# A change to a kernel

A Trainium2 kernel in Tile. Each change is traced through the code before it is run; then its result is given, and at the end why.

## The inputs

From the reference program:

~~~python
D_MODEL = 1024
BATCH = 1
SEQ = 512
DEPTH = 1
N_HEADS = 8
HEAD_DIM = 64
V_DIM = 2 * HEAD_DIM
QK_WIDTH = N_HEADS * 2 * HEAD_DIM
ATTN_WIDTH = N_HEADS * V_DIM
LRU_WIDTH = D_MODEL
LRU_BLOCKS = 8
LRU_BLOCK = LRU_WIDTH // LRU_BLOCKS
CONV_WIDTH = 4
LRU_C = 8.0
D_FF = 4 * D_MODEL
N_BUCKETS = 32
MAX_DISTANCE = 128
Q_BLOCK = 128
EPS = 1e-6
IN_WIDTH = 3 * QK_WIDTH // 2 * 0 + QK_WIDTH + QK_WIDTH + ATTN_WIDTH + 2 * LRU_WIDTH + 2 * D_MODEL
N_NSA_HEADS = 8
N_NSA_KV = 2
NSA_GROUP = N_NSA_HEADS // N_NSA_KV
N_FOX_HEADS = 8
D_NSA = N_NSA_HEADS * HEAD_DIM
D_FOX = N_FOX_HEADS * HEAD_DIM
D_MIX = D_NSA + D_FOX
D_KV = N_NSA_KV * HEAD_DIM
D_PROJ = D_NSA + 6 * D_KV + 3 * N_NSA_HEADS + 3 * D_FOX + N_FOX_HEADS
CMP_BLOCK = 32
CMP_STRIDE = 16
CMP_HIDDEN = 128
SEL_BLOCK = 64
SEL_TOPK = 16
WINDOW = 512
N_EXPERTS = 32
TOP_K = 4
D_FF_2 = D_MODEL
SWIGLU_LIMIT = 7.0
SWIGLU_ALPHA = 1.702
PLE_DIM = 256
NEG = -1e30
FORCED_SCORE = 1e9
_drawn_inputs = setup_inputs
def setup_inputs(seed=0):
    out = dict(first_inputs(seed))
    for name, value in second_inputs(seed + 1).items():
        if name != "x":
            out[name + "_2"] = value
    return out
def setup_inputs(seed=0):
    import zlib
    import numpy as np
    out = dict(_drawn_inputs(seed))
    spreads = {}
    factors = {'lambda_q1': 130.727,
     'b_rg_a': 8.0,
     'b_rg_x': 8.0,
     'ln1_2': 2.77,
     'pe_cmp_k_2': 5.148,
     'gn_nsa_2': 12.923,
     'gn_fox_2': 12.805,
     'b_router_2': 14.208,
     'b_up_2': 37.777,
     'b_down_2': 116.098,
     'ln_ple_2': 200.0,
     'ln_f_2': 22.443,
     'pe_cmp_v_2': 4.031,
     'ln2_2': 4.626}
    for name, (base, spread) in spreads.items():
        noise = np.random.default_rng([zlib.crc32(name.encode()), seed]).standard_normal(out[name].shape)
        drawn = base * np.exp(spread * noise) if base else spread * noise
        out[name] = __import__('jax').numpy.asarray(drawn.astype(out[name].dtype))
    for name, factor in factors.items():
        out[name] = (out[name] * factor).astype(out[name].dtype)
    return out
~~~

## The kernel

This version passes the check below. Parts that the changes do not touch are left out, as marked.

~~~python
import math
from contextlib import ExitStack
from functools import partial
import numpy as np
import concourse.bass as bass
import concourse.tile as tile
from concourse import mybir
from concourse.bass import ds
F32 = mybir.dt.float32
F32R = mybir.dt.float32r
BF = mybir.dt.bfloat16
I32 = mybir.dt.int32
U32 = mybir.dt.uint32
AF = mybir.ActivationFunctionType
OP = mybir.AluOpType
AX = mybir.AxisListType
# ... lines 17 to 21 left out
S, D, TB, KC = 512, 1024, 4, 8
NE, TT = 32, 128
GELU_C = 0.7978845608028654
CST = {"ident": (0, 128), "flip": (128, 128), "before": (256, 128), "ones": (384, 128),
# ... lines 26 to 28 left out
def constants():
    c = np.zeros((128, CSTW), np.float32)
    def put(name, a):
        o, n = CST[name]
        c[:, o:o + n] = np.asarray(a, np.float32).reshape(128, n)
# ... lines 34 to 62 left out
    oh = np.zeros((33, 640), np.float32)
# ... lines 64 to 69 left out
def chunks(w, cols=256):
    k, n = w.shape
    return np.ascontiguousarray(w.reshape(k // 128, 128, n // cols, cols).transpose(2, 1, 0, 3))
def lay_out(inp):
# ... lines 74 to 92 left out
    o["w_down"] = np.concatenate([chunks(a["w_down"][0][q * 1024:(q + 1) * 1024]) for q in range(4)])
    o["relb"] = np.concatenate([a["rel_bias"], np.ones((1, 8), np.float32)])
# ... lines 95 to 99 left out
    cols = [r(kc, 128), r(vc, 128), r(ks, 128), r(kw, 128)] + qn
    for j in range(4):
        cols += [r(qf + 128 * j, 128), r(kf + 128 * j, 128)]
    cols += [r(vs, 128), r(vw, 128), r(vf, 512)]
    o["w_in2"] = chunks(w2[:, np.concatenate(cols)])
    gf = np.zeros((D, 64), np.float32)
# ... lines 106 to 112 left out
    o["pe_c"] = np.concatenate([pair(a["pe_cmp_k_2"][0]), pair(a["pe_cmp_v_2"][0])], 2)
    o["w_out2"] = chunks(a["w_out_2"][0])
    o["w_r"] = chunks(a["w_router_2"][0], 32)[0]
    o["ln2c"] = rows8(a["ln2_2"][0])
    o["b_r"] = a["b_router_2"]
    o["w_up2"] = np.ascontiguousarray(
# ... lines 119 to 125 stand in the diff
    return {k: np.ascontiguousarray(v) for k, v in o.items()}
class K:
    def __init__(self, ctx, tc, a, out, dbg=None):
        self.ctx, self.tc, self.nc, self.a, self.out, self.dbg = ctx, tc, tc.nc, a, out, dbg
    def tap(self, name, ap):
        if self.dbg and name in self.dbg:
            self.nc.sync.dma_start(self.dbg[name], ap)
    def setup(self):
        tc, nc, ctx = self.tc, self.nc, self.ctx
        self.cp = ctx.enter_context(tc.tile_pool(name="cp", bufs=1))
        self.wp = ctx.enter_context(tc.tile_pool(name="wp", bufs=2))
        self.sm = ctx.enter_context(tc.tile_pool(name="sm", bufs=4))
        self.psum = ctx.enter_context(tc.tile_pool(name="ps", bufs=2, space=PSUM))
        self.dr = ctx.enter_context(tc.tile_pool(name="dr", bufs=1, space=DRAM))
        self.c = {}
        for n in ("ident", "nhalf", "flip", "ones"):
            o, w = CST[n]
            t = self.cp.tile([128, w], F32, name="c_" + n)
            nc.scalar.dma_start(t, self.a["cst"][:, o:o + w])
            self.c[n] = t
        self.ident = self.c["ident"]
        self.bigs = ExitStack()
        self.big = self.bigs.enter_context(tc.tile_pool(name="big", bufs=1, side="right"))
    def const(self, pool, n):
        o, w = CST[n]
        t = pool.tile([128, w], F32, name="c_" + n)
        self.nc.scalar.dma_start(t, self.a["cst"][:, o:o + w])
        return t
    def pm(self, name, *dims):
        t = self.psum.tile([128, 512], F32, name=name)[:, :math.prod(dims)]
        if len(dims) == 1:
            return t
        ax = "abcd"[:len(dims)]
        return t.rearrange(f"p ({' '.join(ax)}) -> p {' '.join(ax)}", **dict(zip(ax, dims)))
    def load_w(self, src, to=None):
        nc = self.nc
        raw = self.wp.tile([128, 8, 256], F32, name="raw")
        nc.sync.dma_start(raw, src)
        wh, wl = to or [self.wp.tile([128, 8, 256], F32R, name=n) for n in ("wh", "wl")]
        nc.scalar.activation(wh, raw, AF.Copy)
        nc.vector.tensor_tensor(wl, raw, wh.bitcast(F32), op=OP.subtract)
        return wh, wl
    def rstd(self, ss, width):
        n = ss.shape[1]
        m = self.sm.tile([128, n], F32, name=f"rm{n}")
        self.nc.vector.tensor_scalar(m, ss, 1.0 / width, EPS, op0=OP.mult, op1=OP.add)
        r = self.sm.tile([128, n], F32, name=f"rs{n}")
        self.nc.gpsimd.tensor_tensor(r, m, self.c["nhalf"][:, :n], op=OP.pow)
        return r
    def split(self, hi, lo, src, scale=None):
        nc = self.nc
        if scale is None:
            nc.scalar.activation(hi, src, AF.Copy)
            nc.vector.tensor_tensor(lo, src, hi.bitcast(F32), op=OP.subtract)
        else:
            nc.scalar.activation(hi, src, AF.Copy, scale=scale)
            nc.vector.scalar_tensor_tensor(lo, src, scale, hi.bitcast(F32), op0=OP.mult, op1=OP.subtract)
    def load_4(self, src, extra):
        e = [self.big.tile([128, 2, 8, 256], F32R, name=n) for n in extra]
        return [self.load_w(src[j], (e[j - 2][:, 0], e[j - 2][:, 1]) if j > 1 else None) for j in range(4)]
    def add_rows(self, ws, tb, act, j):
        p = self.pm("mm" if j % 2 else "lg", 256)
        self.n_mode(ws[j], tb, act, p)
        c = slice(j * 256, j * 256 + 256)
        self.nc.vector.tensor_tensor(self.x[:, tb, c], self.x[:, tb, c], p, op=OP.add)
# ... lines 191 to 194 left out
    def t_mode(self, w, m, act, ps, width=128, half=None):
        wh, wl = w
# ... lines 197 to 201 left out
    def n_mode(self, w, tb, act, ps, kc=KC):
        wh, wl = w
        ah, al = act
        c = slice(tb * 128, tb * 128 + 128)
        self.mm3(ps, [x for k in range(kc) for x in
                      ((ah[:, k, c], wh[:, k]), (ah[:, k, c], wl[:, k]), (al[:, k, c], wh[:, k]))])
    def gain(self, pool, i, bufs=1, queue=None):
# ... lines 209 to 212 left out
    def norm_rows(self, x, g, h, tb, segs=1):
        nc = self.nc
        ss = self.sm.tile([128, segs], F32, name="ss")
        w = D // segs
        for s in range(segs):
            c = slice(s * w, s * w + w)
            nc.scalar.activation(h[:, c], x[:, tb, c], AF.Square, accum_out=ss[:, s:s + 1])
        r = self.rstd(ss, w)
        for s in range(segs):
            c = slice(s * w, s * w + w)
            nc.vector.scalar_tensor_tensor(h[:, c], x[:, tb, c], r[:, s:s + 1], g[:, c], op0=OP.mult, op1=OP.mult)
        return r
# ... lines 225 to 247 left out
    def bt(self, n):
        return self.big.tile([128, KC, S], F32R, name=n)
    def xrows(self):
        return self.big.tile([128, TB, D], F32, name="b0")
    def block1(self):
        tc, nc, a = self.tc, self.nc, self.a
        hT = self.bt("b0"), self.bt("b1")
        self.rows, self.vs = {}, {}
        with tc.tile_pool(name="t0", bufs=1) as t0:
# ... lines 257 to 262 left out
                h = t0.tile([128, D], F32, name="hrow", bufs=2)
# ... lines 264 to 266 left out
        with tc.tile_pool(name="tn", bufs=2) as tn:
            self.tn = tn
            with tc.tile_pool(name="tr", bufs=2) as t1:
# ... lines 270 to 273 left out
            with tc.tile_pool(name="ta", bufs=2) as t1:
                self.attention1(t1, hT)
            with tc.tile_pool(name="tm", bufs=1) as tm:
# ... lines 277 to 283 left out
    def bias_table(self, t0):
# ... lines 285 to 295 left out
        oh = t0.tile([33, 640], F32, name="oh", bufs=1)
# ... lines 297 to 305 left out
        ws = [self.load_w(a["w_in"][j])]
# ... lines 307 to 333 left out
        rows, vs, heads = self.rows, self.vs, {}
# ... lines 335 to 350 left out
            bias = t1.tile([128, S], F32, name="bias")
# ... lines 352 to 354 left out
        late = []
# ... lines 356 to 372 left out
        for _ in fill:
# ... lines 374 to 387 left out
        pr = t0.tile([128, 64], F32, name="lprod", bufs=1)
# ... lines 389 to 397 left out
        q, k, bias = head
# ... lines 399 to 423 left out
        at = t1.tile([128, 4, 128], F32, name="at")
# ... lines 425 to 435 left out
        ss = self.sm.tile([128, TB], F32, name="ss4")
        nc.vector.tensor_reduce(ss, o, axis=AX.X, op=OP.add)
# ... lines 438 to 441 left out
        for tb in range(TB):
            nc.tensor.transpose(pt[:, tb], o[:, tb], self.ident)
        self.split(attn[0][:, h], attn[1][:, h], pt.rearrange("p t q -> p (t q)"), scale=gs[:, 2:3])
    def rnn(self, t1, hT):
        nc, a = self.nc, self.a
        rc = self.cp.tile([128, 8, 8], F32, name="rnn_c")
# ... lines 448 to 461 left out
        for j in range(4):
            wx = self.load_w(a["w_in"][12 + j])
            wg = self.load_w(a["w_in"][16 + j])
            for m in range(2):
# ... lines 466 to 475 left out
                for g in range(2):
                    pg = self.pm("lg", S)
# ... lines 478 to 502 left out
    def merge_part(self, j, hT):
        nc, a = self.nc, self.a
        part = self.part_a, self.part_r = self.row().rearrange("p (m t) -> p m t", m=2), [self.column(j % 2) for _ in range(2)]
# ... lines 506 to 515 left out
    def merge1(self, tm, hT):
# ... lines 517 to 533 left out
        for tb in range(TB):
            nc.scalar.dma_start(self.x[:, tb], a["x"][tb * 128:(tb + 1) * 128, :])
        ws = self.load_4(a["w_out"], ("b4", "b5"))
        self.h2 = self.bt("b2"), self.bt("b3")
        for tb in range(TB):
# ... lines 539 to 544 left out
    def mlp1(self, tm):
        nc, a = self.nc, self.a
        g = self.gain(tm, 2)
        for q in range(4):
            up = (self.bt("b4"), self.bt("b5")) if q % 2 == 0 else [tm.tile([128, KC, S], F32R, name=f"mg{i}") for i in range(2)]
            for c in range(4):
# ... lines 551 to 556 left out
                for m in range(2):
# ... lines 558 to 560 left out
                    nc.scalar.activation(r, ps[m], AF.Relu)
                    nc.vector.tensor_mul(r, r, r)
                    self.split(up[0][:, 2 * c + m], up[1][:, 2 * c + m], r)
            wd = a["w_down"][4 * q:4 * q + 4]
            if q < 3:
                for c in range(4):
                    w = self.load_w(wd[c])
                    for tb in range(TB):
                        p = self.pm("mm", 256)
                        self.n_mode(w, tb, up, p)
                        cc = slice(c * 256, c * 256 + 256)
                        nc.vector.tensor_tensor(self.x[:, tb, cc], self.x[:, tb, cc], p, op=OP.add)
                continue
            ws = self.load_4(wd, ("b4", "b5"))
            self.u = self.bt("b2"), self.bt("b3")
            for tb in range(TB):
                for j in range(4):
                    self.add_rows(ws, tb, up, j)
                h = self.row()
                self.norm_rows(self.x, g, h, tb)
                self.to_t(h, tb, *self.u)
    def block2(self):
        tc, a = self.tc, self.a
        self.acc = self.dr.tile([S + TT, D], F32, name="acc")
        self.xs = self.dr.tile([S + TT, D], F32, name="xs")
        with tc.tile_pool(name="t6", bufs=1) as t6:
            mix = self.attention2(t6, self.u)
        self.rts = ExitStack()
        self.rt = self.rts.enter_context(tc.tile_pool(name="rt", bufs=1))
        with tc.tile_pool(name="t7", bufs=1) as t7:
# ... lines 591 to 600 stand in the diff
        nc, a, tc = self.nc, self.a, self.tc
        self.o = o = self.big.tile([128, TB, D], F32, name="b1")
        qks = self.big.tile([128, 6, S], F32, name="b4")
        qn, ksw = [qks[:, i] for i in range(4)], [qks[:, 4 + i] for i in range(2)]
        vvn = self.big.tile([128, TB * D], F32, name="b5")
        vv = vvn[:, 0:TB * 768].rearrange("p (t c) -> p t c", t=TB)
        neg8 = vvn[:8, TB * 768:]
        f0, _ = CST["neg8"]
        nc.scalar.dma_start(neg8, a["cst"][:8, f0:f0 + 1024])
        dist = self.const(t6, "dist")
        qsc = self.const(t6, "qscale")
        off = [0, 128, 384, 768]
        late, heads = [], {}
        def v_chunk(i):
            w = self.load_w(a["w_in2"][8 + i])
            for t2 in range(2):
                p = self.pm("mm", 2, 256)
                for k in range(2):
                    self.n_mode(w, 2 * t2 + k, u, p[:, k])
                    if k == 0:
                        yield
                nc.scalar.activation(vv[:, 2 * t2:2 * t2 + 2, i * 256:i * 256 + 256], p, AF.Copy)
                yield
        def columns(i, done):
            w = self.load_w(a["w_in2"][i])
            for m in range(2):
                p = self.pm("mm", S)
                for half in range(2):
                    self.t_mode(w, m, u, p, half=half)
                    if half == 0:
                        yield
                done(m, p)
                yield
# ... lines 634 to 662 left out
            h = tx.tile([128, D], F32, name="hrow", bufs=2)
# ... lines 664 to 675 left out
        with tc.tile_pool(name="tf", bufs=1) as tf:
            run(v_chunk(1))
            with tc.tile_pool(name="tg", bufs=1) as tg:
# ... lines 679 to 682 left out
            def dense():
                yield from fox_qk(1)
                with tc.tile_pool(name="tk", bufs=1) as tk:
                    pkv = {}
                    yield from columns(0, pkv.__setitem__)
                    two = [fox_qk(2), self.compress(t6, tk, pkv, heads)]
# ... lines 689 to 713 left out
        with tc.tile_pool(name="tc", bufs=1) as tcp:
            self.compressed(t6, tcp, qn, *heads["c"], gate)
        with tc.tile_pool(name="tx", bufs=1) as tx:
            g = self.gain(tx, 6)
            mix = self.bt("b2"), self.bt("b3")
# ... lines 719 to 736 left out
    def map_block(self, tp, qb, q, k, bias, slope, s, pv, v, done, act=0, bank="lg"):
        nc = self.nc
        n = (qb + 1) * 128
        lg = self.pm(bank, S)
# ... lines 741 to 750 left out
        at = tp.tile([128, 4, 128], F32, name="at", bufs=3)
# ... lines 752 to 760 left out
    def gates(self, t6, tg, u):
# ... lines 762 to 764 left out
        wh = tg.tile([128, KC, 64], F32R, name="gfh")
        wl = tg.tile([128, KC, 64], F32R, name="gfl")
# ... lines 767 to 772 left out
        for tb in range(TB):
# ... lines 774 to 785 left out
        for tb in range(TB):
            nc.tensor.transpose(pc[:8, tb], z[:, tb], self.ident)
        ct = t6.tile([8, S], F32, name="ct")
        nc.vector.tensor_tensor_scan(ct, self.c["ones"][:8, 0:1].to_broadcast([8, S]), pc[:8].rearrange("p t q -> p (t q)"), 0.0, OP.mult, OP.add)
        pq = self.pm("tr", 4, 128)
        for tb in range(TB):
# ... lines 792 to 795 left out
    def compress(self, t6, tk, pkv, heads):
# ... lines 797 to 804 left out
        for i, p in sorted(pkv.items()):
            e = tk.tile([128, 16, 2, 31], F32, name="kve")
            for g in range(2):
                for par in range(2):
                    src = p[g * 64:g * 64 + 64, par:S]
                    src = bass.AP(tensor=src.tensor, offset=src.offset, ap=[list(src.ap[0]), [2, 16], [16, 31]])
                    rows = slice(par * 64, par * 64 + 64)
# ... lines 812 to 828 left out
            po = self.pm("lg", S)
# ... lines 830 to 848 left out
    def compressed(self, t6, tc, qn, kc, vc, gate):
# ... lines 850 to 855 left out
        for t2 in range(2):
# ... lines 857 to 861 left out
            lg = self.pm("lg", 2, 4, 2, 32)
            for u in range(2):
                qb = 2 * t2 + u
                for j in range(4):
                    nc.tensor.matmul(lg[:, u, j], qn[j][:, qb * 128:qb * 128 + 128], kc, start=True, stop=True)
            st = tc.tile([128, 16, 32], F32, name="cst")
            sv = st.rearrange("p (u j g) c -> p u j (g c)", u=2, j=4)
            for j in range(4):
                nc.vector.scalar_tensor_tensor(sv[:, :, j], lg[:, :, j].rearrange("p u g c -> p u (g c)"), 2.0 ** -(j + 1),
                                               cb[:, :, j].rearrange("p u g c -> p u (g c)"), op0=OP.mult, op1=OP.add)
            m = self.sm.tile([128, 16], F32, name="cmax")
            nc.vector.tensor_reduce(m, st, axis=AX.X, op=OP.max)
            nc.vector.tensor_tensor(st, st, m[:, :, None].to_broadcast([128, 16, 32]), op=OP.subtract)
            nc.scalar.activation(st, st, AF.Exp)
            s = self.sm.tile([128, 2, 4, 2], F32, name="csum")
            nc.vector.tensor_reduce(s.rearrange("p u j g -> p (u j g)"), st, axis=AX.X, op=OP.add)
# ... lines 878 to 884 left out
            for u in range(2):
                sv = st.rearrange("p (u j g) c -> p u g j c", u=2, j=4)
                rv = s.rearrange("p u j g -> p u g j")
                nc.vector.tensor_tensor(pn[:, u], sv[:, u], rv[:, u, :, :, None].to_broadcast([128, 2, 4, 32]), op=OP.mult)
            pt = self.pm("tr", 4, 128)
            for u in range(2):
                for g in range(2):
                    nc.tensor.transpose(pt[:, 2 * u + g], pn[:, u, g].rearrange("p j c -> p (j c)"), self.ident)
            at = t6.tile([128, 4, 128], F32, name="at", bufs=3)
            nc.scalar.activation(at, pt, AF.Copy)
            for u in range(2):
                po = self.pm("lg", 512)
                for g in range(2):
                    nc.tensor.matmul(po[:, g * 256:g * 256 + 256], at[:, 2 * u + g], vc[g].rearrange("p r d -> p (r d)"),
# ... lines 899 to 907 stand in the diff
        with self.tc.issue_after(self.written.ins):
            for n in range(2, 4):
                self.fetch(n)
    def fetch(self, n, queue=None):
        if n < NE * 12:
            name, _, i = self.ORDER[n % 12]
            src = self.a[name][n // 12, i]
        elif n < NE * 12 + 5:
            i = n - NE * 12
            src = (self.a["w_pg"][i - 1] if i else self.a["w_ple"]).rearrange("p k f -> p (k f)")
        else:
# ... lines 919 to 926 stand in the diff
        with ExitStack() as es:
            mp = es.enter_context(tc.tile_pool(name="mp", bufs=1))
            m = self.m = {}
            m["mm"] = [self.pm(n, 512) for n in ("mm", "mm", "lg", "lg")]
            m["bb"] = [self.pm("pv", 512) for i in range(2)]
            m["tr"] = [self.pm("tr", 4, 128) for i in range(2)]
# ... lines 933 to 940 stand in the diff
            h = mp.tile([128, 2, KC, 128], F32R, name="h")
            m["h"] = h[:, 0], h[:, 1]
            xb = mp.tile([128, 2, KC, 128], F32R, name="xb")
            m["xb"] = xb[:, 0], xb[:, 1]
            b5 = self.big.tile([128, 4, D], F32, name="b5")
            m["xg"] = [mp.tile([128, D], F32, name="xg"), b5[:, 0]]
            for i, n in enumerate(("y", "act", "actb")):
# ... lines 948 to 975 stand in the diff
                with tc.If((flags[e // 16] >> (e % 16)) & 1) as cmp:
# ... lines 977 to 984 stand in the diff
                    self.far(er, it)
        self.rts.close()
    def slot_tiles(self, mp, n):
        return {"q": mp.tile([128, 4, 6], F32, name=n + "q"), "f": mp.tile([128, 4], F32, name=n + "f"),
                "idx": mp.tile([128, 4, 1], I32, name=n + "i"), "w": mp.tile([128, 4], F32, name=n + "w")}
    def tr(self):
# ... lines 991 to 997 stand in the diff
    def scatter(self, y, sl, i):
        self.nc.gpsimd.indirect_dma_start(out=self.acc[:],
                                          out_offset=bass.IndirectOffsetOnAxis(ap=sl["idx"][:, i], axis=0), in_=y,
                                          in_offset=None, compute_op=OP.add)
    def flip(self, rows, to, h):
        p = self.tr()
        for k in range(4):
            self.nc.tensor.transpose(p[:, k], rows[:, (4 * h + k) * 128:(4 * h + k + 1) * 128], self.ident)
        self.split(to[0][:, 4 * h:4 * h + 4], to[1][:, 4 * h:4 * h + 4], p)
    def part(self, p, x, i, pair, one):
        nc = self.nc
        name, c, _ = self.ORDER[i]
# ... lines 1010 to 1030 stand in the diff
        if i < 8:
            return mm[(s + i // 2) % 4]
        return mm[(s + i % 2) % 4]
    def finish(self, e):
        nc, m = self.nc, self.m
        sl, i = m["sl"][e // 4 % 2], e % 4
        for c in range(2):
            nc.scalar.activation(m["y"][0][:, 512 * c:512 * c + 512], self.bank(e, 8 + c), AF.Copy, scale=sl["w"][:, i:i + 1])
        self.scatter(m["y"][0], sl, i)
    def expert(self, e, two):
        nc, m = self.nc, self.m
        one = m["one"][e % 2]
        x = m["x"][e % 2]
        sb = m["sl"][2]
        bb = m["bb"]
        if two:
            po = m["pos"]
            nc.vector.tensor_scalar(po, self.posm[:, :, e:e + 1], -128.0, None, op0=OP.add)
# ... lines 1049 to 1055 stand in the diff
            if i == 7:
                for h in range(2):
# ... lines 1058 to 1072 stand in the diff
                self.select(e + 1)
            if i in (3, 7):
                c = i // 4
                self.swiglu(self.bank(e, i - 3), self.bank(e, i - 1), m["act"][0][:, 512 * c:512 * c + 512])
            if i in (5, 9):
# ... lines 1078 to 1088 stand in the diff
            self.scatter(m["actb"][0], sb, 0)
    def far(self, er, it):
        nc, m, a = self.nc, self.m, self.a
        sb, jb, po, rw, one = m["sl"][2], m["jb"], m["pos"], m["rw"], m["one"][0]
# ... lines 1093 to 1099 stand in the diff
            self.flip(m["xg"][0], m["x"][0], h)
        keep = {(NE * 12 + i) % self.RAW for i in range(5)}
        free = [r for i, r in enumerate(self.raws) if i not in keep]
        for i in range(12):
# ... lines 1104 to 1111 stand in the diff
                self.flip(m["act"][0], m["h"], c)
        for c in range(2):
            nc.scalar.activation(m["y"][0][:, 512 * c:512 * c + 512], self.bank(0, 8 + c), AF.Copy, scale=sb["w"][:, 0:1])
        self.scatter(m["y"][0], sb, 0)
    def route_constants(self, t7):
        nc, a, rt = self.nc, self.a, self.rt
        self.iotab = rt.tile([128, 128], BF, name="iotab")
# ... lines 1119 to 1128 stand in the diff
        nc.scalar.dma_start(self.wr, a["w_r"])
        gc = t7.tile([128, KC], F32, name="gcol")
        nc.scalar.dma_start(gc, a["ln2c"])
        nc.vector.tensor_tensor(self.wr, self.wr, gc[:, :, None].to_broadcast([128, KC, NE]), op=OP.mult)
        self.br = t7.tile([128, NE], F32, name="br")
        s = a["b_r"]
        nc.scalar.dma_start(self.br, bass.AP(tensor=s.tensor, offset=s.offset, ap=[[0, 128], [1, NE]]))
        self.rc = {n: self.const(t7, n) for n in ("iota", "col", "before")}
        nc.vector.tensor_copy(self.iotab, self.rc["iota"])
        z = t7.tile([128, KC, 128], F32, name="xrT", bufs=2).rearrange("p k f -> p (k f)")
        nc.vector.memset(z, 0.0)
        nc.gpsimd.dma_start(self.xs[S:], z)
        nc.gpsimd.dma_start(self.acc[S:], z)
        nc.vector.tensor_copy(self.rw[:, :, :, 0], self.rc["col"][:, 0:1, None].to_broadcast([128, TB, NE]))
        for tb in range(TB):
# ... lines 1144 to 1158 stand in the diff
        xT = t7.tile([128, KC, 128], F32, name="xrT", bufs=2)
        def turn(q):
            p = self.pm("tr", 4, 128)
# ... lines 1162 to 1183 stand in the diff
        nc.vector.max_index(i8, v8, lg)
        nc.vector.tensor_copy(idf, i8)
        a4, a4w, wd, w4, sw = sm("a4", [4, NE]), sm("a4w", [4, NE]), sm("wd", [NE]), sm("w4", [4]), sm("sw", [1])
        msk, sofar = sm("msk", [NE]), self.sofar
        nc.vector.tensor_tensor(a4, self.rc["iota"][:, None, 0:NE].to_broadcast([128, 4, NE]),
                                idf[:, 0:4, None].to_broadcast([128, 4, NE]), op=OP.is_equal)
        nc.vector.tensor_reduce(msk, a4.rearrange("p j e -> p e j"), axis=AX.X, op=OP.add)
        p = self.pm("mm", NE)
# ... lines 1192 to 1237 stand in the diff
        for i in range(n):
            self.noh += 1
            oh = m["oh"][self.noh % 2]
# ... lines 1241 to 1255 stand in the diff
            tp = es.enter_context(tc.tile_pool(name="tp", bufs=1))
            pt = tp.tile([128, 2, S], F32, name="pt")
            nc.scalar.dma_start(pt, a["p_t"])
            g = self.gain(tp, 4, 2)
            g2 = self.gain(tp, 5, 2)
            ph = tp.tile([128, 2, S], F32R, name="pth")
# ... lines 1262 to 1280 stand in the diff
            self.tap("h5", x)
            row = lambda: tp.tile([128, D], F32, name="hrow", bufs=4)
            h = [row() for tb in range(TB)]
            for tb in range(TB):
                self.norm_rows(x, g, h[tb], tb)
            self.to_t(h[0], 0, *hT)
            for tb in range(TB):
                for j in range(4):
                    c = slice(256 * j, 256 * j + 256)
                    p = self.pm("mm" if j % 2 else "lg", 256)
                    self.n_mode(ws[j], tb, hT, p)
                    sg = tp.tile([128, 256], F32, name="psg", bufs=3)
                    nc.scalar.activation(sg, p, AF.Sigmoid)
                    nc.vector.tensor_mul(sg, sg, ple[:, tb, c])
                    nc.vector.tensor_tensor(x[:, tb, c], x[:, tb, c], sg, op=OP.add)
# ... lines 1296 to 1298 left out
                self.norm_rows(x, g2, y, tb)
# ... lines 1300 to 1324 left out
~~~

## The check

Each version is built for the chip and then run in the instruction-level simulator with its race detector on. The run must end, and the outputs must be finite and agree with the reference within bounds. A version can fail by a data race, a semaphore race, a deadlock, NaN or inf, wrong values, a read of memory that it has not written, or a refusal by the build. The simulator fills memory that was never written with NaN and refuses most reads of bytes that still belong to an earlier tile. Tile gives a tile its slot at its first write; tiles of one tag take their slots in the order in which the code first writes them, while other ready work may be reordered; a deadlock over slots is found when the kernel is built.

## Change 1, to the kernel above

~~~diff
--- before.py
+++ after.py
@@ -119,7 +119,8 @@
         a["w_up_2"][0].reshape(NE, 2, 4, 128, 2, 2, 512).transpose(0, 5, 4, 1, 3, 2, 6)).reshape(NE, 8, 128, 2048)
     o["w_dn2"] = np.ascontiguousarray(
         a["w_down_2"][0].reshape(NE, 2, 4, 128, 2, 512).transpose(0, 4, 1, 3, 2, 5)).reshape(NE, 4, 128, 2048)
-    o["b_ud"] = np.concatenate([a["b_up_2"][0], a["b_down_2"][0]], 1)
+    o["b_up"] = a["b_up_2"][0]
+    o["b_dn"] = a["b_down_2"][0]
     o["p_t"] = np.ascontiguousarray(a["p_2"][0, 0].T.reshape(2, 128, 512).transpose(1, 0, 2))
     o["w_ple"] = chunks(a["w_ple_2"][0], 1024)[0]
     o["w_pg"] = chunks(a["w_ple_gate_2"][0])
@@ -591,10 +592,14 @@
             g2 = self.gain(t7, 3)
             ws = self.load_4(a["w_out2"], ("b4", "b5"))
             self.route_constants(t7)
+            for tb in range(2):
+                for j in range(2):
+                    self.add_rows(ws, tb, mix, j)
             blocks = [self.route(t7, tb, g2, ws, mix) for tb in range(TB)]
             for i in range(TB + 2):
-                for b in blocks[max(i - 2, 0):i + 1][::-1]:
+                for b in blocks[max(i - 4, 0):i + 1][::-1]:
                     next(b, None)
+            self.late = blocks
             self.moe_weights()
         self.tap("x4", self.x)
     def attention2(self, t6, u):
@@ -899,9 +904,9 @@
                                      start=True, stop=True)
                 nc.scalar.activation(self.o[:, 2 * t2 + u, 0:512], po, AF.Copy)
     ORDER = [("w_up2", c, i) for c in range(8) for i in (c,)] + [("w_dn2", 0, 0), ("w_dn2", 1, 2), ("w_dn2", 0, 1), ("w_dn2", 1, 3)]
-    RAW = 7
+    RAW, PAIRS = 9, 3
     def moe_weights(self):
-        b = [self.big.tile([128, 2, 2048], F32, name=n) for n in ("b1", "b2", "b3")]
+        b = [self.big.tile([128, 2, 2048], F32, name=n) for n in ("b1", "b2", "b3", "b0")]
         self.raws = [t[:, i] for t in b for i in range(2)]
         for n in range(2):
             self.fetch(n)
@@ -919,8 +924,8 @@
             return
         (queue or self.nc.sync).dma_start(self.raws[n % self.RAW], src)
     def unfold(self, n):
-        if n < NE * 12:
-            wh, wl = self.pairs[n % 4]
+        if n < NE * 12 + 3:
+            wh, wl = self.pairs[n % self.PAIRS]
             self.split(wh, wl, self.raws[n % self.RAW])
     def moe(self):
         tc, nc, a = self.tc, self.nc, self.a
@@ -933,8 +938,7 @@
             self.ntr = 0
             self.raws.append(mp.tile([128, 2048], F32, name="raw"))
             w = lambda n: self.wp.tile([128, 2048], F32R, name=n)
-            b0 = self.big.tile([128, 2, 2048], F32R, name="b0")
-            self.pairs = [(w("wh"), w("wl")), (w("wh"), w("wl")), (w("raw"), w("raw")), (b0[:, 0], b0[:, 1])]
+            self.pairs = [(w("wh"), w("wl")), (w("wh"), w("wl")), (w("raw"), w("raw"))]
             b4 = self.big.tile([128, 4, KC, 128], F32R, name="b4")
             m["x"] = [(b4[:, 0], b4[:, 1]), (b4[:, 2], b4[:, 3])]
             self.b4 = b4
@@ -948,28 +952,33 @@
                 m[n] = [b5[:, 1 + i]]
             for n in ("g", "sg", "lin"):
                 m[n] = mp.tile([128, 512], F32, name=n)
-            m["one"] = [mp.tile([64, 128], F32R, name=f"one{i}") for i in range(2)]
+            m["one"] = [mp.tile([128, 128], F32R, name=f"one{i}") for i in range(2)]
             m["oh"] = [mp.tile([128, TB, 128], BF, name=f"oh{i}") for i in range(2)]
+            m["seven"] = mp.tile([128, 2], F32, name="seven")
+            for i, v in enumerate((7.0, float(np.float32(1.702) * np.float32(7.0)))):
+                nc.vector.memset(m["seven"][:, i:i + 1], v)
             self.noh = 0
             m["sl"] = [self.slot_tiles(mp, f"s{i}") for i in range(3)]
             m["jb"] = mp.tile([128, 1], F32, name="jb")
             m["pos"] = mp.tile([128, TB, 1], F32, name="farpos")
             m["rw"] = mp.tile([128, TB, 1, 6], BF, name="farrw")
-            put = lambda i, n: self.slots(m["sl"][0], self.posm[:, :, i:i + n], self.rw[:, :, i:i + n], i)
-            put(0, 1)
+            m["rc"] = {n: self.const(mp, n) for n in ("iota8", "ecode", "jcode")}
+            m["rk"] = mp.tile([128, 64], F32, name="rk")
+            self.slots(m["sl"][0], self.posm[:, :, 0:1], self.rw[:, :, 0:1], only=3)
             first = self.gather(m["xg"][0], m["sl"][0], 0)
-            for n in range(2):
-                self.unfold(n)
             with tc.issue_after(first.ins):
                 for n in range(4, self.RAW + 2):
+                    if n >= self.RAW:
+                        self.unfold(n - self.RAW)
                     self.fetch(n, nc.gpsimd)
-            self.select(0)
-            put(1, 3)
-            self.overflow(mp, m["g"], m["lin"])
+            self.overflow(mp)
+            while self.late:
+                self.late = [b for b in self.late if next(b, 0) != 0]
             flags = [nc.values_load(self.ovi[0:1, 17 + i:18 + i], min_val=0, max_val=65535,
                                     skip_runtime_bounds_check_because="sixteen bits") for i in range(2)]
             nfar = nc.values_load(self.ovi[0:1, 16:17], min_val=0, max_val=8,
                                   skip_runtime_bounds_check_because="at most 8 tiles of 128 beyond 256 rows of an expert")
+            self.select(0)
             for h in range(2):
                 self.flip(m["xg"][0], m["x"][0], h)
             for e in range(NE):
@@ -977,8 +986,10 @@
                     self.expert(e, True)
                 with cmp.Else():
                     self.expert(e, False)
+            self.unfold(NE * 12 + 2)
             self.finish(NE - 1)
             with tc.If(nfar > 0):
+                self.beyond()
                 with tc.For_i(0, nfar, 1) as it:
                     er = nc.values_load(self.ovi[0:1, ds(it, 1)], engines=(mybir.EngineType.SP, mybir.EngineType.DVE),
                                         min_val=0, max_val=NE - 1, skip_runtime_bounds_check_because="an expert's number")
@@ -991,7 +1002,7 @@
         self.ntr += 1
         return self.m["tr"][self.ntr % 2]
     def select(self, e):
-        self.nc.vector.tensor_copy(self.m["one"][e % 2], self.eye2[:, e:e + 1].to_broadcast([64, 128]))
+        self.nc.vector.tensor_copy(self.m["one"][e % 2], self.eye2[:, e:e + 1].to_broadcast([128, 128]))
     def gather(self, to, sl, i):
         return self.nc.gpsimd.indirect_dma_start(out=to, out_offset=None, in_=self.xs[:],
                                                  in_offset=bass.IndirectOffsetOnAxis(ap=sl["idx"][:, i], axis=0))
@@ -1010,21 +1021,23 @@
         if name == "w_up2":
             kh, col = c % 2, D * (c // 2 % 2) + 512 * (c // 4)
         else:
-            kh, col = (i - 8) // 2, 2 * D + 512 * c
-        if kh == 0:
-            nc.tensor.matmul(p, one, self.bud[:, col:col + 512], start=True, stop=False)
+            kh = (i - 8) // 2
+        up = name == "w_up2"
+        if up and kh == 0:
+            r = slice(64 * (col // D), 64 * (col // D) + 64)
+            nc.tensor.matmul(p, one[r], self.bup[r, col % D:col % D + 512], start=True, stop=False)
         wh, wl = [t.rearrange("p (k f) -> p k f", k=4) for t in pair]
         for k in range(4):
             kk = 4 * kh + k
-            nc.tensor.matmul(p, x[0][:, kk], wh[:, k], start=False, stop=False)
+            nc.tensor.matmul(p, x[0][:, kk], wh[:, k], start=not up and kk == 0, stop=False)
             nc.tensor.matmul(p, x[0][:, kk], wl[:, k], start=False, stop=False)
             nc.tensor.matmul(p, x[1][:, kk], wh[:, k], start=False, stop=(kk == KC - 1))
     def swiglu(self, pg, pl, act):
         nc, m = self.nc, self.m
-        nc.vector.tensor_scalar(m["g"], pg, 7.0, None, op0=OP.min)
-        nc.scalar.activation(m["sg"], m["g"], AF.Sigmoid, scale=1.702)
+        nc.scalar.activation(m["sg"], pg, AF.Relu, scale=-1.0, bias=m["seven"][:, 0:1])
+        nc.scalar.activation(m["sg"], m["sg"], AF.Sigmoid, scale=-1.702, bias=m["seven"][:, 1:2])
+        nc.vector.scalar_tensor_tensor(m["g"], pg, 7.0, m["sg"], op0=OP.min, op1=OP.mult)
         nc.vector.tensor_scalar(m["lin"], pl, -7.0, 7.0, op0=OP.max, op1=OP.min)
-        nc.vector.tensor_tensor(m["g"], m["g"], m["sg"], op=OP.mult)
         nc.vector.scalar_tensor_tensor(act, m["lin"], 1.0, m["g"], op0=OP.add, op1=OP.mult)
     def bank(self, e, i):
         mm, s = self.m["mm"], 2 * (e % 2)
@@ -1049,7 +1062,7 @@
             self.slots(sb, po, self.rw[:, :, e:e + 1])
             self.gather(m["actb"][0], sb, 0)
         def second(i):
-            self.part(bb[i // 2 % 2] if i < 8 else bb[i % 2], m["xb"], i, self.pairs[(e * 12 + i) % 4], one)
+            self.part(bb[i // 2 % 2] if i < 8 else bb[i % 2], m["xb"], i, self.pairs[(e * 12 + i) % self.PAIRS], one)
             if i in (3, 7):
                 c = i // 4
                 self.swiglu(bb[0], bb[1], m["actb"][0][:, 512 * c:512 * c + 512])
@@ -1058,15 +1071,15 @@
                     self.flip(m["actb"][0], m["xb"], h)
         for i in range(12):
             n = e * 12 + i
-            if two and i > 1:
-                second(i - 2)
+            if two and i > 0:
+                second(i - 1)
             self.unfold(n + 2)
             self.fetch(n + 2 + self.RAW)
-            self.part(self.bank(e, i), x if i < 8 else m["h"], i, self.pairs[n % 4], one)
+            self.part(self.bank(e, i), x if i < 8 else m["h"], i, self.pairs[n % self.PAIRS], one)
             if i == 0 and e:
                 self.finish(e - 1)
-            if i == 1 and e % 4 == 3 and e + 1 < NE:
-                g = slice(e + 1, e + 5)
+            if i == 1 and (e == 0 or e % 4 == 3 and e + 1 < NE):
+                g = slice(e + 1, e + 5) if e else slice(0, 4)
                 self.slots(m["sl"][(e + 1) // 4 % 2], self.posm[:, :, g], self.rw[:, :, g])
             if i == 2 and e + 1 < NE:
                 self.gather(m["xg"][(e + 1) % 2], m["sl"][(e + 1) // 4 % 2], (e + 1) % 4)
@@ -1078,11 +1091,10 @@
                 self.flip(m["act"][0], m["h"], i // 8)
             if i in (6, 8) and e + 1 < NE:
                 self.flip(m["xg"][(e + 1) % 2], m["x"][(e + 1) % 2], (i - 6) // 2)
-            if two and i == 1:
+            if two and i == 0:
                 for h in range(2):
                     self.flip(m["actb"][0], m["xb"], h)
         if two:
-            second(10)
             second(11)
             for c in range(2):
                 nc.scalar.activation(m["actb"][0][:, 512 * c:512 * c + 512], bb[c], AF.Copy, scale=sb["w"][:, 0:1])
@@ -1093,7 +1105,7 @@
         nc.vector.tensor_copy(jb, self.ovf[:, ds(it + 8, 1)])
         nc.vector.tensor_scalar(po, self.posm[:, :, ds(er, 1)], jb, None, op0=OP.subtract)
         nc.vector.tensor_copy(rw, self.rw[:, :, ds(er, 1), :])
-        nc.vector.tensor_copy(one, self.eye2[:, ds(er, 1)].to_broadcast([64, 128]))
+        nc.vector.tensor_copy(one, self.eye2[:, ds(er, 1)].to_broadcast([128, 128]))
         self.slots(sb, po, rw)
         self.gather(m["xg"][0], sb, 0)
         for h in range(2):
@@ -1104,8 +1116,8 @@
             name, _, k = self.ORDER[i]
             raw = free[i % len(free)]
             nc.sync.dma_start(raw, a[name][ds(er, 1), k].rearrange("a p f -> p (a f)"))
-            self.split(*self.pairs[i % 4], raw)
-            self.part(self.bank(0, i), m["x"][0] if i < 8 else m["h"], i, self.pairs[i % 4], one)
+            self.split(*self.pairs[i % self.PAIRS], raw)
+            self.part(self.bank(0, i), m["x"][0] if i < 8 else m["h"], i, self.pairs[i % self.PAIRS], one)
             if i in (3, 7):
                 c = i // 4
                 self.swiglu(self.bank(0, i - 3), self.bank(0, i - 1), m["act"][0][:, 512 * c:512 * c + 512])
@@ -1119,10 +1131,10 @@
         self.posm = rt.tile([128, TB, NE], F32, name="posm")
         self.rw = rt.tile([128, TB, NE, 6], BF, name="rwt")
         self.slotc = self.const(rt, "slot")
-        self.eye2 = rt.tile([64, 32], F32, name="eye2")
-        o, _ = CST["eye2"]
-        nc.scalar.dma_start(self.eye2, a["cst"][:64, o:o + 32])
-        self.bud = rt.tile([64, 3 * D], F32R, name="bud")
+        self.eye2 = self.const(rt, "eye2")
+        self.bup = rt.tile([128, D], F32R, name="bup")
+        self.bdn = rt.tile([96, D], F32R, name="bdn")
+        self.w3 = rt.tile([128, TB, 3, NE], F32R, name="w3")
         self.ovf = rt.tile([128, 19], F32, name="ovf")
         self.ovi = rt.tile([128, 19], I32, name="ovi")
         self.wr = t7.tile([128, KC, NE], F32, name="wr")
@@ -1144,15 +1156,17 @@
             nc.vector.memset(self.rw[:, tb, :, 1], float(tb * 128))
         nc.vector.memset(self.rw[:, :, :, 2], 1.0)
         self.sofar = rt.tile([128, TB, NE], F32, name="sofar")
-        for i in range(3):
-            b = t7.tile([64, D], F32, name="braw")
-            for h in range(2):
-                nc.scalar.dma_start(b[32 * h:32 * h + 32], a["b_ud"][:, i * D:(i + 1) * D])
-            c = slice(i * D, (i + 1) * D)
-            nc.scalar.activation(self.bud[:, c], b, AF.Copy)
+        for to, name, cols in ((self.bup, "b_up", (0, 0, D, D)), (self.bdn, "b_dn", (0, 0, 0))):
+            n = 32 * len(cols)
+            b = t7.tile([128, D], F32, name="braw")
+            for i, c in enumerate(cols):
+                nc.scalar.dma_start(b[32 * i:32 * i + 32], a[name][:, c:c + D])
+            nc.scalar.activation(to, b[:n], AF.Copy)
             t = t7.tile([128, KC, 128], F32, name="xrT", bufs=2).rearrange("p k f -> p (k f)")
-            nc.vector.tensor_copy(t[32:64], self.bud.bitcast(F32)[32:64, c])
-            nc.vector.tensor_tensor(self.bud[32:64, c], b[32:64], t[32:64], op=OP.subtract)
+            for i in (1, 3) if n == 128 else (2,):
+                r = slice(32 * i, 32 * i + 32)
+                nc.vector.tensor_copy(t[r], to.bitcast(F32)[r])
+                nc.vector.tensor_tensor(to[r], b[r], t[r], op=OP.subtract)
     def route(self, t7, tb, g, ws, mix):
         nc, a, x = self.nc, self.a, self.x
         rows = slice(tb * 128, tb * 128 + 128)
@@ -1162,22 +1176,28 @@
             for k in range(4):
                 nc.tensor.transpose(p[:, k], x[:, tb, (4 * q + k) * 128:(4 * q + k + 1) * 128], self.ident)
             nc.scalar.activation(xT[:, 4 * q:4 * q + 4], p, AF.Copy)
+        h = t7.tile([128, D], F32, name="hrow", bufs=2)
+        ss = self.sm.tile([128, 4], F32, name="ss4")
         for j in range(4):
-            self.add_rows(ws, tb, mix, j)
+            if tb > 1 or j > 1:
+                self.add_rows(ws, tb, mix, j)
+            c = slice(j * 256, j * 256 + 256)
+            nc.scalar.activation(h[:, c], x[:, tb, c], AF.Square, accum_out=ss[:, j:j + 1])
             if j == 2:
                 turn(0)
         turn(1)
-        nc.scalar.dma_start(self.acc[rows, :], x[:, tb])
-        h = t7.tile([128, D], F32, name="hrow", bufs=2)
-        r = self.norm_rows(x, g, h, tb)
-        self.written = nc.sync.dma_start(self.xs[rows, :], h)
+        s1 = self.sm.tile([128, 1], F32, name="ss1")
+        nc.vector.tensor_reduce(s1, ss, axis=AX.X, op=OP.add)
+        r = self.rstd(s1, D)
         yield
         p = self.pm("mm", NE)
         for k in range(KC):
             nc.tensor.matmul(p, xT[:, k], self.wr[:, k], start=(k == 0), stop=(k == KC - 1))
-        sm = lambda n, shape, dt=F32: t7.tile([128, *shape], dt, name=n)
+        sm = lambda n, shape, dt=F32: self.rt.tile([128, *shape], dt, name=n)
         lg = sm("rlg", [NE])
         nc.vector.scalar_tensor_tensor(lg, p, r, self.br, op0=OP.mult, op1=OP.add)
+        nc.vector.scalar_tensor_tensor(h, x[:, tb], r, g, op0=OP.mult, op1=OP.mult)
+        self.written = nc.sync.dma_start(self.xs[rows, :], h)
         yield
         v8, i8, idf = sm("v8", [8]), sm("i8", [8], U32), sm("idf", [8])
         nc.vector.max(v8, lg)
@@ -1192,46 +1212,68 @@
         if tb:
             nc.tensor.matmul(p, self.c["ones"], sofar[:, tb - 1], start=True, stop=False)
         nc.tensor.matmul(p, self.rc["before"], msk, start=(tb == 0), stop=True)
+        nc.vector.scalar_tensor_tensor(self.posm[:, tb], p, 1.0, msk, op0=OP.add, op1=OP.mult)
+        nc.vector.tensor_scalar(self.posm[:, tb], self.posm[:, tb], -1.0, None, op0=OP.add)
+        if tb:
+            nc.vector.tensor_tensor(sofar[:, tb], sofar[:, tb - 1], msk, op=OP.add)
+        else:
+            nc.vector.tensor_copy(sofar[:, 0], msk)
+        yield
         nc.vector.tensor_scalar(w4, v8[:, 0:4], v8[:, 0:1], None, op0=OP.subtract)
         nc.scalar.activation(w4, w4, AF.Exp, accum_out=sw)
         nc.vector.reciprocal(sw, sw)
         nc.vector.tensor_scalar(w4, w4, sw, None, op0=OP.mult)
         nc.vector.tensor_tensor(a4w, a4, w4[:, :, None].to_broadcast([128, 4, NE]), op=OP.mult)
         nc.vector.tensor_reduce(wd, a4w.rearrange("p j e -> p e j"), axis=AX.X, op=OP.add)
+        w3 = self.w3[:, tb]
+        for i in (0, 2):
+            nc.scalar.activation(w3[:, i], wd, AF.Copy)
+        nc.vector.tensor_tensor(w3[:, 1], wd, w3[:, 0].bitcast(F32), op=OP.subtract)
         for i in range(3):
             nc.vector.tensor_copy(self.rw[:, tb, :, 3 + i], wd)
             if i < 2:
                 nc.vector.tensor_tensor(wd, wd, self.rw[:, tb, :, 3 + i], op=OP.subtract)
-        nc.vector.scalar_tensor_tensor(self.posm[:, tb], p, 1.0, msk, op0=OP.add, op1=OP.mult)
-        nc.vector.tensor_scalar(self.posm[:, tb], self.posm[:, tb], -1.0, None, op0=OP.add)
-        if tb:
-            nc.vector.tensor_tensor(sofar[:, tb], sofar[:, tb - 1], msk, op=OP.add)
-        else:
-            nc.vector.tensor_copy(sofar[:, 0], msk)
-    def overflow(self, mp, eq, t):
+        yield
+        p = self.pm("tr", 4, 128)
+        nc.tensor.transpose(p[:96, 0], w3.bitcast(F32).rearrange("p a e -> p (a e)"), self.ident)
+        wT = self.rt.tile([96, 128], F32R, name="wT", bufs=2)
+        nc.scalar.activation(wT, p[:96, 0], AF.Copy)
+        for c in range(2):
+            cc = slice(512 * c, 512 * c + 512)
+            p = self.pm("lg", 512)
+            nc.tensor.matmul(p, wT, self.bdn[:, cc], start=True, stop=True)
+            nc.vector.tensor_tensor(x[:, tb, cc], x[:, tb, cc], p, op=OP.add)
+        nc.scalar.dma_start(self.acc[rows, :], x[:, tb])
+    def overflow(self, mp):
         nc, ones = self.nc, self.c["ones"]
-        rc = {n: self.const(mp, n) for n in ("iota8", "ecode", "jcode", "pow")}
+        o, _ = CST["pow"]
+        po = mp.tile([128, 32], F32, name="c_pow")
+        nc.scalar.dma_start(po, self.a["cst"][:, o:o + 32])
         p = self.tr().rearrange("p a b -> p (a b)")
         nc.tensor.matmul(p[:, :NE], ones, self.sofar[:, TB - 1], start=True, stop=True)
-        ov = mp.tile([128, 3, NE], F32, name="ov")
+        ov = self.m["ov"] = mp.tile([128, 3, NE], F32, name="ov")
         for j in range(3):
             nc.vector.tensor_scalar(ov[:, j], p[:, :NE], 128.0 * (j + 1), None, op0=OP.is_gt)
-        nc.vector.tensor_mul(ov[:, 0], ov[:, 0], rc["pow"])
+        nc.vector.tensor_mul(ov[:, 0], ov[:, 0], po)
         nc.vector.tensor_reduce(self.ovf[:, 17:19], ov[:, 0].rearrange("p (a e) -> p a e", a=2), axis=AX.X, op=OP.add)
-        ovv = ov[:, 1:3].rearrange("p j e -> p (j e)")
-        rk = mp.tile([128, 64], F32, name="rk")
+        nc.vector.tensor_reduce(self.ovf[:, 16:17], ov[:, 1:3].rearrange("p j e -> p (j e)"), axis=AX.X, op=OP.add)
+        nc.vector.tensor_copy(self.ovi[:, 16:19], self.ovf[:, 16:19])
+    def beyond(self):
+        nc, m, ones = self.nc, self.m, self.c["ones"]
+        rc = m["rc"]
+        ovv = m["ov"][:, 1:3].rearrange("p j e -> p (j e)")
+        rk = m["rk"]
         nc.vector.tensor_tensor_scan(rk, ones[:, 0:64], ovv, 0.0, OP.mult, OP.add)
-        nc.vector.tensor_copy(self.ovf[:, 16:17], rk[:, 63:64])
         nc.vector.tensor_tensor(rk, rk, ovv, op=OP.mult)
         nc.vector.tensor_scalar(rk, rk, -1.0, None, op0=OP.add)
-        eq, t = [v.rearrange("p (a b) -> p a b", a=8) for v in (eq, t)]
+        eq, t = [m[n].rearrange("p (a b) -> p a b", a=8) for n in ("g", "lin")]
         nc.vector.tensor_tensor(eq, rc["iota8"][:, :, None].to_broadcast([128, 8, 64]),
                                 rk[:, None, :].to_broadcast([128, 8, 64]), op=OP.is_equal)
         for i, n in enumerate(("ecode", "jcode")):
             nc.vector.tensor_tensor(t, eq, rc[n][:, None, :].to_broadcast([128, 8, 64]), op=OP.mult)
             nc.vector.tensor_reduce(self.ovf[:, 8 * i:8 * i + 8], t, axis=AX.X, op=OP.add)
-        nc.vector.tensor_copy(self.ovi, self.ovf)
-    def slots(self, to, pos, rw, at=0):
+        nc.vector.tensor_copy(self.ovi[:, 0:16], self.ovf[:, 0:16])
+    def slots(self, to, pos, rw, at=0, only=6):
         nc, m = self.nc, self.m
         n = pos.shape[2]
         p = self.tr().rearrange("p a b -> p (a b)")
@@ -1241,15 +1283,16 @@
             for tb in range(TB):
                 nc.vector.tensor_scalar(oh[:, tb], self.iotab, pos[:, tb, i:i + 1], None, op0=OP.is_equal)
             for tb in range(TB):
-                nc.tensor.matmul(p[:, 6 * i:6 * i + 6], oh[:, tb], rw[:, tb, i], start=(tb == 0), stop=(tb == TB - 1))
+                nc.tensor.matmul(p[:, 6 * i:6 * i + only], oh[:, tb], rw[:, tb, i, 0:only], start=(tb == 0), stop=(tb == TB - 1))
         c = slice(at, at + n)
         q = to["q"][:, c]
-        nc.vector.tensor_copy(q.rearrange("p a b -> p (a b)"), p[:, :6 * n])
+        nc.vector.tensor_copy(q[:, :, 0:only], p[:, :6 * n].rearrange("p (a b) -> p a b", b=6)[:, :, 0:only])
         nc.vector.tensor_scalar(q[:, :, 2], q[:, :, 2], -1.0, 1.0, op0=OP.mult, op1=OP.add)
         nc.vector.tensor_tensor(q[:, :, 2], q[:, :, 2], self.slotc[:, :n], op=OP.mult)
         nc.vector.tensor_reduce(to["f"][:, c], q[:, :, 0:3], axis=AX.X, op=OP.add)
         nc.vector.tensor_copy(to["idx"][:, c, 0], to["f"][:, c])
-        nc.vector.tensor_reduce(to["w"][:, c], q[:, :, 3:6], axis=AX.X, op=OP.add)
+        if only == 6:
+            nc.vector.tensor_reduce(to["w"][:, c], q[:, :, 3:6], axis=AX.X, op=OP.add)
     def tail(self):
         tc, nc, a = self.tc, self.nc, self.a
         with ExitStack() as es:
@@ -1262,19 +1305,20 @@
             pl = tp.tile([128, 2, S], F32R, name="ptl")
             self.split(ph, pl, pt)
             n = NE * 12
-            pairs = [tuple(self.b4[:, 2 * i:2 * i + 2].rearrange("p a k f -> p (a k f)") for i in range(2))] + self.pairs
-            for i in range(5):
-                self.split(*pairs[i], self.raws[(n + i) % self.RAW])
+            more = [tp.tile([128, 2048], F32R, name=f"wg{i}") for i in range(2)]
+            pairs = self.pairs + [more, self.pairs[0]]
+            self.split(*more, self.raws[(n + 3) % self.RAW])
+            ple = self.big.tile([128, TB, D], F32, name="b0")
             wh, wl = [t.rearrange("p (k f) -> p k f", k=2) for t in pairs[0]]
-            ws = [[t.rearrange("p (k f) -> p k f", k=8) for t in pr] for pr in pairs[1:]]
-            ple = self.big.tile([128, TB, D], F32, name="b5")
             for tb in range(TB):
                 for c in range(2):
-                    p = self.pm("mm", 512)
+                    p = self.pm("mm" if c else "lg", 512)
                     cc = slice(512 * c, 512 * c + 512)
                     self.n_mode((wh[:, :, cc], wl[:, :, cc]), tb, (ph, pl), p, kc=2)
                     nc.scalar.activation(ple[:, tb, cc], p, AF.Copy)
-            x = self.big.tile([128, TB, D], F32, name="b1")
+            self.split(*pairs[0], self.raws[(n + 4) % self.RAW])
+            ws = [[t.rearrange("p (k f) -> p k f", k=8) for t in pr] for pr in pairs[1:]]
+            x = self.big.tile([128, TB, D], F32, name="b4")
             hT = self.bt("b2"), self.bt("b3")
             for tb in range(TB):
                 nc.sync.dma_start(x[:, tb], self.acc[tb * 128:(tb + 1) * 128, :])
~~~

### Trace

1. The diff, hunk by hunk.
- `lay_out`: `b_ud` becomes `b_up`, `b_dn`.
- `block2`: early `add_rows` for tb, j in {0,1}; wider window; `self.late` leaves pool `t7` unfinished.
- `RAW, PAIRS = 9, 3`; tag `b0` of `big` becomes two raws.
- `unfold`: reaches n < 387, modulo 3.
- `moe`: `one` on 128 partitions; `seven`, `rc`, `rk` in `mp`; `only=3`; `late` drained; `select(0)` moved; `unfold(386)`; `beyond`.
- `select`, `far`, `part`: 128-row `one`; bias matmul on `one[r]`, `bup[r]`; down group starts at kk = 0.
- `swiglu`: Relu and Sigmoid read PSUM.
- `expert`: `second` lags by one; `slots` of 0..3 at e = 0.
- `route_constants`: `eye2` by `const`; `bup`, `bdn`, `w3`.
- `route`: five stages; `sm` tiles move to `rt`; down bias added into `x`; `acc` written last.
- `overflow`, `beyond`, `slots`, `tail`: split, `only`, tags `b0` and `b4` for `ple` and `x`.

2. Stage schedule. `route` has four yields, so S1..S5. The loop runs i = 0..5, newest block first: i=0 b0S1; i=1 b1S1 b0S2; i=2 b2S1 b1S2 b0S3; i=3 b3S1 b2S2 b1S3 b0S4; i=4 b3S2 b2S3 b1S4 b0S5; i=5 (`blocks[1:6]`) b3S3 b2S4 b1S5. Left for `late`: b2S5, b3S4, b3S5. `next(b, 0) != 0` keeps a block while it yields None. Round 1: b0, b1 dropped, b2 runs S5 and drops, b3 runs S4. Round 2: b3S5. All finish.

3. Does `late` touch closed `t7`? S4 and S5 use `sm` tiles in `rt`, `w3`, `wT`, `bdn`, `x`, PSUM. `h`, `xT`, `rc`, `wr`, `br` are last used in S2 or S3, all done by i=5.

4. One-slot tags in `rt` (`bufs=1`): `v8`, `a4` are written in S3 and now read in S4, after a yield. The order is reversed, so at i=3 b1S3 is traced before b0S4. Does that close a cycle? `nc.vector.max(v8, lg)` of b1 needs the slot of b0's `v8`, released after `tensor_scalar(w4, v8[:, 0:4], ...)` in b0S4. That instruction needs b0's `v8` and the first `w4` slot only. Its chain `w4`, `sw`, `a4w`, `wd` depends on nothing of b1. Ready work may be reordered, so b0S4 can go first. `rlg`: b1's write in S2 (i=2) precedes b0's read in S3 in trace order, a pattern with the same release: `max(v8, lg)` of b0 needs only a free `v8`. At i=4 b2S3 waits on b1S4, which waits on b0's `w4`, `a4w`, `wd` readers in b0S4. The chain points backwards only.

5. PSUM tags with two slots during the loop. `mm` in S3 of b1 is first written by `matmul(p, ones, sofar[:, 0])` and held until `msk`, hence b0S4. Order at i=3: b3S1 (two `mm`), b2S2, b1S3. b2S2's tile is read by the write of `lg`, which needs b1's `rlg` released by b1S3's `max_index`, needing `v8` from b0S4. b0S4 uses no PSUM, so it proceeds; b1S3's `mm` takes the other slot or follows; b2S2's is released once b1's `max_index` runs, which needs no PSUM. No cycle here.

6. PSUM after the move into `moe`. The pool is `tile_pool(name="ps", bufs=2, space=PSUM)`. `moe` creates `m["mm"]` from ("mm","mm","lg","lg"), `m["bb"]` from "pv" twice, `m["tr"] = [self.pm("tr", 4, 128) for i in range(2)]`: eight tiles, all eight banks by the Trainium skill, "PSUM — Partial Sum Buffer". Each takes its slot at first write.
- `self.ntr = 0`; `slots(..., only=3)` calls `self.tr()`, ntr = 1, and its matmul writes `m["tr"][1]`: first "tr" slot taken.
- `self.overflow(mp)` calls `self.tr()`, ntr = 2; `matmul(p[:, :NE], ones, self.sofar[:, TB - 1], ...)` writes `m["tr"][0]`: second slot taken.
- Both tiles are accessed again by every `flip` up to the last expert and in `far`, so neither is released before the end of `moe`.

7. The drain comes after `overflow`. b2S5 runs `p = self.pm("tr", 4, 128)` and `transpose(p[:96, 0], w3...)`: a third tile of tag "tr". Is there a slot? First writes within a tag follow code order, so it cannot go ahead of `m["tr"][1]` and `m["tr"][0]`. It waits for one release. Does that release depend on b2S5? Chain: transpose, `wT`, `matmul(p, wT, self.bdn[:, cc])` into a "lg" tile, the add into `x`, `dma_start(self.acc[rows, :], x[:, tb])`.
- The "lg" tiles of S5 come in code order before `m["mm"][2]`, first written in expert 0 at i = 4 (`mm[(0 + 2) % 4]`). That write must follow them, so expert 0's second `swiglu`, and the `flip(m["act"][0], m["h"], 1)` at i = 9 into an `m["tr"]` tile, wait on b2S5.
- `scatter` accumulates into `self.acc[:]` after the S5 write; the next `finish` overwrites `m["y"][0]` after that scatter.
- The experts also stand in `tc.If` blocks, traced after the drain as discrete units.
So release of `m["tr"]` needs the experts, the experts need b2S5, and b2S5 needs the release. The cycle holds on any schedule. The passing version had no `pm("tr")` between these points, since all blocks ended in `block2`.

8. A second slot cycle, tag `b0`. `moe_weights` makes a new `b0` tile, raws 6 and 7, while `x` (earlier `b0`) is read until b3S5. `fetch(6)` waits for that release. The gpsimd fetches 9 and 10 go to raws 0, 1 after `unfold(0)`, `unfold(1)`. S5 needs neither, so this only adds waiters to step 7.

9. Pairs modulo 3. At step n, `second(i - 1)` reads pair (n−1)%3, then `unfold(n + 2)` overwrites (n+2)%3, the same pair, after the read. `second(11)` reads pair (12e+11)%3 = 2; the last unfold, 12e+13, wrote pair 1. `fetch(n + 11)` targets raw (n+2)%9, just unfolded. Tail: 384, 385, 386 land in pairs 0, 1, 2; raws are 6, 7, 8, 0, 1; `ple` on `b0` follows the reads of raws 6, 7.

10. Operands. `one[r]` and `bup[r]` both start at 0 or 64. The subtract takes `b[r]` and `t[r]` on equal start partitions. `swiglu` reads at most one PSUM tensor per instruction; sigmoid(1.702·7 − 1.702·relu(7 − g)) = sigmoid(1.702·min(g, 7)). `w3` = hi, lo, hi against `bdn` = hi, hi, lo gives the three products. Rows 64..127 of `eye2` come from `constants`, left out. `only=3` reads `rw` columns 0..2, written in `route_constants`; `w` of slot 0 is written at e = 0, i = 1, before `finish(0)`. `ovi[16:19]` is written before `values_load`, `ovi[0:16]` in `beyond` before the loop.

11. Space. `rt` gains `bup`, `bdn` 4 KiB each, `w3` 1.5 KiB, `wT` and the `sm` tiles, and loses `bud` 12 KiB; `tp` gains 16 KiB after `mp` and `rt` close. The total cannot be formed from the printed lines.

12. Weighing. The certain fault is step 7: three live tiles of tag "tr" on two slots, with the release depending on the waiting transpose. It should be met at build as a slot deadlock, before any value is computed. A space refusal is possible but unsupported. The forecast is a deadlock.

Verdict before the run: it deadlocks (chance of passing: 6 in 100).

### Result

The version deadlocked.

~~~text
DeadlockException: Deadlock detected!
Tile tr_12072 (needed by I-12073, InstMatmult from kernel.py::1238) is waiting for a slot of tag 'tr' (without tag= or offset=, a tile's tag is its name) of pool 'ps' (bufs=2); all of that tag's slots are held by tr_11988, tr_11989.
Tile b0_11973 (needed by I-12052, InstDMACopy from kernel.py::925) is waiting for a slot of tag 'b0' (without tag= or offset=, a tile's tag is its name) of pool 'big' (bufs=1); all of that tag's slots are held by b0_4479.
If the tiles on a line above must be live at the same time, raise bufs= for their tag or give some of them another tag.
  line 1365, in kernel: with tile.TileContext(nc) as tc, ExitStack() as ctx:
~~~

## Trying a fix

Step 7 found it: `tr_12072` is the late transpose at line 1238; `tr_11988` and `tr_11989` are `m["tr"]`. `b0_11973` behind `b0_4479` is step 8's waiter. Separately, step 9 missed `far`: its splits overwrite pairs 0 to 2, already holding 384 to 386.

~~~diff
--- before.py
+++ after.py
@@ -995,4 +995,6 @@
                                         min_val=0, max_val=NE - 1, skip_runtime_bounds_check_because="an expert's number")
                     self.far(er, it)
+                for i in range(3):
+                    self.unfold(NE * 12 + i)
         self.rts.close()
     def slot_tiles(self, mp, n):
@@ -1235,5 +1237,5 @@
                 nc.vector.tensor_tensor(wd, wd, self.rw[:, tb, :, 3 + i], op=OP.subtract)
         yield
-        p = self.pm("tr", 4, 128)
+        p = self.pm("lg", 4, 128)
         nc.tensor.transpose(p[:96, 0], w3.bitcast(F32).rearrange("p a e -> p (a e)"), self.ident)
         wT = self.rt.tile([96, 128], F32R, name="wT", bufs=2)
~~~

Of PSUM, late blocks take only "lg" tiles, and `m["mm"][2]` is first written in expert 0, after the drain; each "lg" tile is freed by `wT` or the add, so `x` ends and `b0` is released. After `far`, raws 6 to 8, kept by `keep`, refill the three pairs. The patch adds no tile. The `eye2` rows, left out, and the unknown space total remain risks, so a pass is likelier than not. Chance of passing: 66 in 100.

The patched version passed the check.

The pass confirms that moving the late transpose to "lg" cures the reported deadlock; the patched version was not run on a chip. The change is kept. The late transpose now shares the two "lg" slots with its sums. The refill after `far` was not tested alone, and no result shows that `nfar > 0` occurred, so that hunk is not proven.

## Why change 1 failed

By the check's description and the message, a tag has `bufs` slots, and a tile keeps its slot from its first write to its last use. A deferred stage therefore must not need a new tile of a tag whose slots are held by tiles whose last users depend on that stage. Before the change `block2` finished every block before `moe` wrote its long-lived PSUM tiles.

On a chip. The build stops while the instructions are being ordered, so no program exists and nothing reaches a chip.

The trace in hindsight. The forecast was right. Steps 6 and 7 decided it.

Step 1 says of `swiglu` that "Relu and Sigmoid read PSUM", which is false of the Sigmoid: it reads `m["sg"]`, a tile of `mp`, and of the two only the Relu reads PSUM. The forecast does not rest on it.

A false phrase, step 6: "Both tiles are accessed again by every `flip`". Each `flip` calls `self.tr()` once and touches one tile; the conclusion stands.

Step 8's heading, "A second slot cycle", is contradicted by the pass: the patched version keeps the fetches into `b0` ahead of the drain. The step's last sentence, that this only adds waiters, is the right reading. That `x` sits on `b0` fits `xrows`, but the assignment is left out.

Step 9 missed that `far` splits into `self.pairs[i % self.PAIRS]` after 384 to 386 were unfolded there, so `nfar > 0` would overwrite weights that `tail` reads. The patched version unfolds them again after the loop, from raws that `keep` spares; no run shows that fault by itself.

The patched version's pass eases the doubts of steps 10 (`eye2`, left out) and 11, in the build and the simulator only.

To carry over. When a stage that allocates a pool tile is deferred into a later phase, count per tag the tiles already written and still used there against `bufs`. If they fill the tag and their later users depend on the deferred stage, the build deadlocks.
